# A change to a kernel

A Trainium2 kernel in raw Bass. Each change is traced through the code before it is run; then its result is given, and at the end why.

## The inputs

From the reference program:

~~~python
D_MODEL = 1024
BATCH = 1
SEQ = 256
DEPTH = 2
N_A_LAYERS = DEPTH // 2
N_B_LAYERS = DEPTH - N_A_LAYERS
RMS_EPS = 1e-6
RWKV_HEAD = 64
RWKV_HEADS = D_MODEL // RWKV_HEAD
LORA_DECAY = 64
LORA_AAA = 64
LORA_MV = 32
LORA_GATE = 160
LNX_EPS = 64e-5
ATT_HEAD = 64
HEADS_PER_GROUP = D_MODEL // ATT_HEAD
DILATED_GROUPS = ((128, 1), (512, 4), (2048, 16))
N_GROUPS = len(DILATED_GROUPS)
BLOCK = 128
ROPE_THETA = 10000.0
Q_WIDTH = N_GROUPS * HEADS_PER_GROUP * ATT_HEAD
O_WIDTH = HEADS_PER_GROUP * ATT_HEAD
D_FF = -(-8 * D_MODEL // (3 * 256)) * 256
kernel_name = "yoco_rwkv7_dilated_window_hybrid"
_drawn_inputs = setup_inputs
def setup_inputs(seed: int = 0) -> dict:
    key = jax.random.key(seed)
    ks = iter(jax.random.split(key, 64))
    D, NA, NB = D_MODEL, N_A_LAYERS, N_B_LAYERS
    nrm = lambda shape, scale: jax.random.normal(next(ks), shape, jnp.float32) * scale
    gain = lambda shape: 1.0 + nrm(shape, 0.02)
    return {
        "x": nrm((BATCH, SEQ, D), 1.0),
        "a_norm_g": gain((NA, D)),
        "a_mu": jax.random.uniform(next(ks), (NA, 6, D), jnp.float32),
        "a_w_r": nrm((NA, D, D), D ** -0.5),
        "a_w_k": nrm((NA, D, D), D ** -0.5),
        "a_w_v": nrm((NA, D, D), D ** -0.5),
        "a_w0": jax.random.uniform(next(ks), (NA, D), jnp.float32, -6.5, -1.5),
        "a_w1": nrm((NA, D, LORA_DECAY), D ** -0.5),
        "a_w2": nrm((NA, LORA_DECAY, D), 0.1 * LORA_DECAY ** -0.5),
        "a_a0": nrm((NA, D), 0.1),
        "a_a1": nrm((NA, D, LORA_AAA), D ** -0.5),
        "a_a2": nrm((NA, LORA_AAA, D), 0.5 * LORA_AAA ** -0.5),
        "a_v0": nrm((NA - 1, D), 0.1),
        "a_v1": nrm((NA - 1, D, LORA_MV), D ** -0.5),
        "a_v2": nrm((NA - 1, LORA_MV, D), 0.5 * LORA_MV ** -0.5),
        "a_g1": nrm((NA, D, LORA_GATE), D ** -0.5),
        "a_g2": nrm((NA, LORA_GATE, D), LORA_GATE ** -0.5),
        "a_k_k": 0.85 + nrm((NA, D), 0.05),
        "a_k_a": 1.0 + nrm((NA, D), 0.05),
        "a_r_k": -0.04 + nrm((NA, RWKV_HEADS, RWKV_HEAD), 0.02),
        "a_lnx_g": gain((NA, D)),
        "a_lnx_b": nrm((NA, D), 0.01),
        "a_w_o": nrm((NA, D, D), D ** -0.5),
        "kv_norm_g": gain((D,)),
        "w_kv": nrm((D, 2 * Q_WIDTH), D ** -0.5),
        "k_norm_g": gain((N_GROUPS, ATT_HEAD)),
        "b_norm_g": gain((NB, D)),
        "b_w_q": nrm((NB, D, Q_WIDTH), D ** -0.5),
        "b_q_norm_g": gain((NB, N_GROUPS, ATT_HEAD)),
        "b_w_o": nrm((NB, O_WIDTH, D), O_WIDTH ** -0.5),
        "f_norm_g": gain((DEPTH, D)),
        "f_w_gu": nrm((DEPTH, D, 2 * D_FF), D ** -0.5),
        "f_w_down": nrm((DEPTH, D_FF, D), D_FF ** -0.5),
    }
def setup_inputs(seed=0):
    import zlib
    import numpy as np
    out = dict(_drawn_inputs(seed))
    spreads = {}
    factors = {'a_w1': 8.0,
     'a_w2': 8.0,
     'a_lnx_g': 5.291,
     'a_lnx_b': 8.0,
     'kv_norm_g': 8.0,
     'k_norm_g': 8.0,
     'b_norm_g': 8.0,
     'b_q_norm_g': 8.0,
     'f_norm_g': 2.877}
    for name, (base, spread) in spreads.items():
        noise = np.random.default_rng([zlib.crc32(name.encode()), seed]).standard_normal(out[name].shape)
        drawn = base * np.exp(spread * noise) if base else spread * noise
        out[name] = __import__('jax').numpy.asarray(drawn.astype(out[name].dtype))
    for name, factor in factors.items():
        out[name] = (out[name] * factor).astype(out[name].dtype)
    return out
~~~

## The kernel

This version passes the check below. Parts that the changes do not touch are left out, as marked.

~~~python
import math
import numpy as np
import concourse.bass as bass
from concourse import mybir
from contextlib import ExitStack
F32 = mybir.dt.float32
I32 = mybir.dt.int32
F32R = mybir.dt.float32r
ALU = mybir.AluOpType
ACT = mybir.ActivationFunctionType
AX = mybir.AxisListType
P = 128
D, T = 1024, 256
KT, RT = D // P, T // P
HD = 64
LW, LG = 64, 160
FF = -(-8 * D // (3 * 256)) * 256
NF = FF // P
GROUPS = ((128, 1), (512, 4), (2048, 16))
NG = len(GROUPS)
KAPPA = math.exp(-0.5)
RMS_EPS, LNX_EPS = 1e-6, 64e-5
LEVELS = 7
NEG = -1e30
SCALE = HD ** -0.5
ROWS = ["mu0", "mu1", "mu2", "mu3", "mu4", "mu5", "w0", "a0", "k_k", "k_a", "r_k", "lnx_g", "lnx_b", "norm_g"]
NR = len(ROWS)
# ... lines 28 to 57 left out
CONSTS = constants()
CAT = {}
# ... lines 60 to 63 left out
NCONST = _at
def program(nc, ins, out):
    ctx = ExitStack()
    with ctx:
        def sb(name, shape, dt=F32):
            return ctx.enter_context(nc.sbuf_tensor(name, shape, dt))
        def sem(name):
            return ctx.enter_context(nc.semaphore(name))
        x = sb("x", [P, RT, D])
        cst = sb("cst", [P, NCONST])
        gain = sb("gain", [P, 2, D])
        rows = sb("rows", [P, D])
        par = sb("par", [P, KT, NR])
        omk = sb("omk", [P, KT])
        onec = sb("onec", [P, P])
        mhalf = sb("mhalf", [P, 16])
        small = sb("small", [P, 64])
        ring = sb("ring", [P, 6144])
        wmix = sb("wmix", [P, 4, KT * 256])
        WORK = 28000
        pg = sb("pg", [P, 2, NR + 1])
        pl = sb("pl", [P, 2, 2])
        wa2 = sb("wa2", [2 * LW, 256])
        g2s = sb("g2s", [P, 2, 256])
        gsm = sb("gsm", [P, 64])
        first = ExitStack()
        work = first.enter_context(nc.sbuf_tensor("work", [P, WORK], F32))
        def C(name):
            a, n = CAT[name]
            return cst[:, a:a + n]
        ident, halves = C("ident"), C("halves")
        class Carve:
            def __init__(self, at=0):
                self.at = at
            def take(self, size, pattern=None, **k):
                v = work[:, self.at:self.at + size]
                self.at += size
                assert self.at <= WORK, self.at
                return v.rearrange(pattern, **k) if pattern else v
        bank = [ctx.enter_context(nc.psum_tensor(f"bank{i}", [P, 512], F32)) for i in range(3)]
        wide = ctx.enter_context(nc.psum_tensor("wide", [P, 1024], F32))
        bank += [wide[:, 0:512], wide[:, 512:1024]]
        wide2 = ctx.enter_context(nc.psum_tensor("wide2", [P, 1024], F32))
        bank += [wide2[:, 0:512], wide2[:, 512:1024]]
        bank += [ctx.enter_context(nc.psum_tensor("bank7", [P, 512], F32))]
        bank = [b[:, :] for b in bank]
        names = {}
        def S(name):
            if name not in names:
                names[name] = sem(name)
            return names[name]
# ... lines 115 to 117 left out
        M = work[:, 0:8 * 512].rearrange("p (u m t) -> p u m t", u=8, m=4)
# ... lines 119 to 162 left out
        on = cg.take(512, "p (c n i) -> p c n i", c=2, n=2)
# ... lines 164 to 168 left out
        BLK = (slice(0, HD), slice(HD, P))
        NGRP = D // 256
        WO_BANKS = (0, 1, 5, 7)
        EARLY = 2
        MB, MK = (3, 4), (2, 5)
        first.close()
        second = ExitStack()
        def sb2(name, shape, dt=F32):
            return second.enter_context(nc.sbuf_tensor(name, shape, dt))
# ... lines 178 to 184 left out
        PASSES = ((0, 0), (0, 1), (1, 0))
        side = rows[:, 0:512].rearrange("p (m t) -> p m t", m=2)
        gsum, usum = rows[:, 512:768], rows[:, 768:1024]
        def gu_bank(b, m):
            return bank[4 + 2 * b + m]
# ... lines 190 to 193 left out
        second.close()
        def sbv(name, shape):
            h = sb(name, shape)
            return h[tuple(slice(0, n) for n in shape)]
        hkq = ctx.enter_context(nc.sbuf_tensor("hkq", [P, 2, 2, KT * T], F32R))
        kparts, qparts = (hkq[:, w, :, :].rearrange("p s (k t) -> p s k t", k=KT) for w in range(2))
        rot = sbv("rot", [P, 2, 2, RT, NG, HD])
        qkg = sbv("qkg", [P, 2, NG, HD])
        asq = sbv("asq", [P, 384])
        akn, am1, am2 = (sbv(n, [P, NG, 2, HD]) for n in ("akn", "am1", "am2"))
        used = 2 * 2 * KT * T + 8 * RT // 2 * NG * HD + 2 * NG * HD + 384 + 3 * NG * 2 * HD
        sb("to_hsp", [P, 2 * 2 * 3072 - used])
        oT = sbv("oT", [P, KT, T])
        once = sbv("once", [P, 4608])
        ahn, ahn2 = (once[:, w * RT * D:(w + 1) * RT * D].rearrange("p (r d) -> p r d", r=RT) for w in range(2))
        akr = once[:, 0:1536].rearrange("p (j n) -> p j n", j=4)
        pr1, pT0, pT1 = (once[:, 1536 + 1024 * i:2560 + 1024 * i].rearrange("p (h n) -> p h n", h=2) for i in range(3))
        pr0 = rows[:, :].rearrange("p (h n) -> p h n", h=2)
        turned_qk = sbv("turned_qk", [P, 2 * NG * T])
        kTt, qTt = (turned_qk[:, w * NG * T:(w + 1) * NG * T].rearrange("p (g t) -> p g t", g=NG) for w in range(2))
        Vs = sbv("Vs", [P, RT, 384])
        HALF = KT // 2 * NG * P
        UNITS, RAWS = 6, 3
        wpj = ctx.enter_context(nc.sbuf_tensor("wpj", [P, 2, 2, HALF], F32R))
        pr, pT = (pr0, pr1), (pT0, pT1)
        OUT_BANKS = (0, 1, 3, 2)
        SCORES = ((bank[2], bank[7]), (bank[3], bank[5]))
        OUT = (bank[4][:, 0:P], bank[6][:, 0:P])
        BLOCKS = [[(0, 0), (0, 1), (1, r), (2, r)] for r in range(RT)]
        def by_parity(part, j, r):
            return part[:, 4 * j:4 * j + 4, :].rearrange("p k (c h a) -> p k c h a", c=2, h=2)[:, :, :, r, :]
        def of_parity(b):
            return bank[b].rearrange("p (q a c) -> p q c a", q=4, c=2)
        QK = ((bank[2], bank[7]), (bank[3], bank[5]))
        rawh = [ring[:, i * HALF:(i + 1) * HALF] for i in range(RAWS)]
        asm = gsm
        MS, MV, RS = ([asm[:, a:a + 6] for a in at] for at in ((16, 40), (24, 52), (32, 58)))
        wo_v = wmix[:, :, :].rearrange("p a (b n) -> p (a b) n", n=D)
        s_ident, s_const, s_rows, s_lora = S("ident_loaded"), S("const_loaded"), S("rows_loaded"), S("lora_loaded")
        s_lora_g = S("lora_g_loaded")
        s_x = [S(f"x{r}_loaded") for r in range(RT)]
        s_gain = [S("gain0_loaded"), S("gain1_loaded")]
        s_wm = [S(f"wmix{i}_loaded") for i in range(4)]
        s_l2 = S("lora2_loaded")
        s_gu = [S(f"gate_up{i}_loaded") for i in range(2)]
        s_dn = [S(f"down{i}_loaded") for i in range(2)]
        s_raw = [S(f"projection_weights{i}_loaded") for i in range(RAWS)]
        s_wo, s_qkg, s_out = S("wo_loaded"), S("qk_gains_loaded"), S("stored")
        block = ctx.enter_context(nc.Block())
        @block.sync
        def _(sp):
            for r in range(RT):
                sp.dma_start(x[:, r, :], ins["x"][0][r * P:(r + 1) * P, :]).then_inc(s_x[r], 16)
            def load_gain(i, src):
                sp.dma_start(gain[:, i, :], src.partition_broadcast(P)).then_inc(s_gain[i], 16)
# ... lines 249 to 254 left out
            def load_mix(it):
# ... lines 256 to 273 left out
                sp.dma_start(wmix[:, 3, :].rearrange("p (n d) -> p n d", n=2),
                             wo_rows[0 if it is None else it]).then_inc(s_wm[3], 16)
            load_mix(None)
            load_gain(1, ins["f_norm_g"][0])
            for it in range(1, NGRP):
                load_mix(it)
            def load_ffn(layer, f, b, n, first):
                gu = ins["f_w_gu"][layer].rearrange("(k p) (m n) -> p m k n", p=P, m=2)
                if not first:
                    sp.wait_ge(S("dve_gu_lo"), n)
                for m in range(2):
                    sp.dma_start(raw[b][:, 0:2048].rearrange("p (k m n) -> p k m n", k=KT, m=2)[:, :, m, :],
                                 gu[:, m, :, bass.ds(f * P, P)]).then_inc(s_gu[b], 16)
                if not first:
                    sp.wait_ge(S("dve_dn_lo"), n)
                sp.dma_start(raw[b][:, 2048:3072], ins["f_w_down"][layer][bass.ds(f * P, P), :]).then_inc(s_dn[b], 16)
            def ffn(layer):
                base = layer * NF
                for b in range(2):
                    load_ffn(layer, b, b, None, True)
                with sp.Fori(1, NF // 2) as i:
                    for b in range(2):
                        done = i * 2 + (base + b - 1)
                        load_ffn(layer, i * 2 + b, b, done, False)
# ... lines 298 to 304 left out
            def load_half(p, u, fresh):
                if not fresh:
                    sp.wait_ge(S("dve_w_lo"), p * UNITS + (u + 1 - RAWS))
                c0 = p * P
                k0 = u % 2 * (KT // 2)
                for g in range(NG):
                    sp.dma_start(rawh[u % RAWS].rearrange("p (k g n) -> p k g n", g=NG, n=P)[:, :, g, :],
                                 srcs[u // 2][:, k0:k0 + KT // 2, g, bass.ds(c0, P)]).then_inc(s_raw[u % RAWS], 16)
            sp.wait_ge(S("dve_gu_lo"), NF)
            sp.wait_ge(S("dve_dn_lo"), NF)
# ... lines 315 to 320 left out
            for u in range(RAWS, UNITS):
                load_half(0, u, False)
            sp.dma_start(wo_v, ins["b_w_o"][0].rearrange("(k p) d -> p k d", p=P)).then_inc(s_wo, 16)
            with sp.Fori(1, KT) as p:
                for u in range(UNITS):
                    load_half(p, u, False)
            sp.wait_ge(S("dve_ahn"), 2 * RT)
            load_gain(0, ins["f_norm_g"][1])
            sp.wait_ge(S("dve_w_lo"), KT * UNITS)
            ffn(1)
            for r in range(RT):
# ... lines 332 to 335 left out
        def _(pe):
            def mm(o, a, b, start=True, stop=True):
                return pe.matmul(o, a, b, start=start, stop=stop)
            def keep_clock(n, b):
                for _ in range(n):
                    mm(bank[b][:, 0:P], ident, ident)
            def turn_rows(src, n0, tiles=range(RT)):
                for r in tiles:
                    pe.wait_ge(S(src[1]), n0 + r + 1)
                    for j in range(2):
                        for q in range(4):
                            k = 4 * j + q
                            m = pe.transpose(bank[2 * r + j][:, q * P:(q + 1) * P], src[0][:, r, k * P:(k + 1) * P], ident)
                        m.then_inc(S("pe_turned"), 1)
# ... lines 350 to 379 left out
            def project(b, i, src, name, quarters=range(4)):
                for n, k0 in ((v // 2, v % 2 * (KT // 2)) for v in quarters):
                    for k in range(k0, k0 + KT // 2):
                        w = wmix[:, i, :].rearrange("p (k n) -> p k n", k=KT)[:, k, n * P:(n + 1) * P]
                        m = mm(bank[b][:, n * T:(n + 1) * T], w, src[:, k, :], k == 0, k == KT - 1)
                if 3 in quarters:
                    m.then_inc(S(name), 1)
            def turn_output(it, chunks=range(2), b=2):
                pe.wait_ge(S("dve_on"), it * 2 + (chunks[-1] - 1))
                for n in range(2):
                    for c in chunks:
                        m = pe.transpose(bank[b][:, (2 * n + c) * P:(2 * n + c + 1) * P], on[:, c, n, :], ident)
                m.then_inc(S("pe_on"), 1)
            def product_o(it, tiles=range(RT), done=0):
                pe.wait_ge(S("dve_y"), it + done)
                if tiles[0] == 0:
                    pe.wait_ge(s_wm[3], it * 16)
                for r in tiles:
                    for j in range(2):
                        for n in range(2):
                            w = wmix[:, 3, :].rearrange("p (n d) -> p n d", n=2)[:, n, j * 512:(j + 1) * 512]
                            m = mm(bank[WO_BANKS[2 * r + j]], yT[:, n, r * P:(r + 1) * P], w, n == 0, n == 1)
                        m.then_inc(S("pe_wo"), 1)
            def group(it, behind=True, ahead=True):
                def next_keys(v):
                    if ahead:
                        if v == 0:
                            pe.wait_ge(s_wm[1], it * 16 + 32)
                        project(7, 1, xk, "pe_k", [v])
                    else:
                        keep_clock((4, 4, 4, 3)[v], 7)
# ... lines 411 to 520 left out
                def hcols(v, u):
                    return v[:, u * HD:(u + 1) * HD]
# ... lines 523 to 586 left out
                def gate_up(f, b, b_free=True):
                    pe.wait_ge(S("dve_gu_lo"), f + (base + 1))
                    if b_free:
                        pe.wait_ge(S("dve_us"), f + (base - 1))
                    for m_ in range(2):
                        o = gu_bank(b, m_)
                        for k in range(KT):
                            mm(o, gus[b][:, 0, k, m_, :], hparts[:, :, k, :], k == 0, False)
                            m = mm(o[:, 0:T], gus[b][:, 1, k, m_, :], hparts[:, 0, k, :], False, k == KT - 1)
                        m.then_inc(S("pe_gu"), 1)
                def down(f, b, first=False, last=False):
                    pe.wait_ge(S("dve_act"), f + (base + 1))
                    pe.wait_ge(S("dve_dn_lo"), f + (base + 1))
                    for r in range(RT):
                        for j in range(2):
                            for n, (sa_, sw) in enumerate(PASSES):
                                m = mm(bank[2 * r + j], asp[:, b, sa_, r * P:(r + 1) * P],
                                       dns[b][:, sw, j * 512:(j + 1) * 512], first and n == 0, last and n == 2)
                            if last:
                                m.then_inc(S("pe_sums"), 1)
                    if not last:
                        m.then_inc(S("pe_dn"), 1)
# ... lines 609 to 628 left out
            def turn_queries(r):
                pe.wait_ge(S("dve_ahn"), RT + r + 1)
                for j in range(2):
                    for q in range(4):
                        k = 4 * j + q
                        m = pe.transpose(bank[4 + 2 * r + j][:, q * P:(q + 1) * P], ahn2[:, r, k * P:(k + 1) * P], ident)
                    m.then_inc(S("pe_turned"), 1)
            def product_out(r, j, ks):
                for k in ks:
                    m = mm(bank[OUT_BANKS[2 * r + j]], oT[:, k, r * P:(r + 1) * P], wo_v[:, k, j * 512:(j + 1) * 512], k == 0, k == KT - 1)
                if KT - 1 in ks:
                    m.then_inc(S("pe_awo"), 1)
            def heads(p, b):
                def project_half(u, tiles=range(RT)):
                    what, h = u // 2, u % 2
                    src = qparts if what == 1 else kparts
                    pe.wait_ge(S("act_w_hi"), p * UNITS + (u + 1))
                    if b is None and what < 2:
                        pe.wait_ge(S("dve_aturned"), 4 * what + 4)
                    for r in tiles:
# ... lines 649 to 653 left out
                        for k in range(KT // 2):
                            for sh in range(2):
                                mm(bank[r][:, 0:384], src[:, sh, h * (KT // 2) + k, r * P:(r + 1) * P],
                                   wpj[:, h, 0, k * 384:(k + 1) * 384], h == 0 and k == 0 and sh == 0, False)
                    pe.wait_ge(S("dve_w_lo"), p * UNITS + (u + 1))
                    for r in tiles:
                        for k in range(KT // 2):
                            m = mm(bank[r][:, 0:384], src[:, 0, h * (KT // 2) + k, r * P:(r + 1) * P],
                                   wpj[:, h, 1, k * 384:(k + 1) * 384], False, h == 1 and k == KT // 2 - 1)
                        m.then_inc(S("pe_half"), 1)
                def turn_qk(w, r):
                    pe.wait_ge(S("dve_kr"), p * 4 + (2 * w + r + 1))
                    for g in range(NG):
                        m = pe.transpose(QK[w][r][:, g * P:(g + 1) * P], akr[:, 2 * w + r, g * P:(g + 1) * P], ident)
                    m.then_inc(S("pe_qkT"), 1)
                def scores(r):
                    if r == 0:
                        pe.wait_ge(S("act_qkT"), b * 4 + 4)
                        if b > 0:
                            pe.wait_ge(S("act_oT"), b * 2)
                    for g in range(NG):
                        keys, at = (slice(0, T), 0) if g == 0 else (slice(r * P, (r + 1) * P), (g + 1) * P)
                        n = keys.stop - keys.start
                        for h in range(2):
                            hp = slice(h * HD, (h + 1) * HD)
                            m = mm(SCORES[r][h][:, at:at + n], qTt[hp, g, r * P:(r + 1) * P], kTt[hp, g, keys])
                            if g == NG - 1:
                                m.then_inc(S("pe_s"), 1)
                def turn_p(r):
                    for h in range(2):
                        pe.wait_ge(S("dve_pn"), b * 4 + (2 * r + h + 1))
                        for j in range(4):
                            m = pe.transpose(SCORES[r][h][:, j * P:(j + 1) * P], pr[r][:, h, j * P:(j + 1) * P], ident)
                        m.then_inc(S("pe_pT"), 1)
                def weigh(r):
                    pe.wait_ge(S("act_pT"), b * 4 + (2 * r + 2))
                    for j, (g, s) in enumerate(BLOCKS[r]):
                        for h in range(2):
                            m = mm(OUT[r][h * HD:(h + 1) * HD, :], Vs[:, s, g * P + h * HD:g * P + (h + 1) * HD],
                                   pT[r][:, h, j * P:(j + 1) * P], j == 0, j == 3)
                    m.then_inc(S("pe_o2"), 1)
                A, B = p is not None, b is not None
                if not A:
                    scores(0)
                    scores(1)
                    pe.wait_ge(s_wo, 16)
                    pe.wait_ge(S("act_Vs"), 2 * KT)
                    pe.wait_ge(S("act_oT"), 2 * (KT - 1))
                    product_out(0, 0, range(KT - 1))
                    turn_p(0)
                    weigh(0)
                    product_out(0, 1, range(4))
                    turn_p(1)
                    product_out(0, 1, range(4, KT - 1))
                    weigh(1)
                    product_out(1, 0, range(2))
                    pe.wait_ge(S("act_oT"), 2 * KT)
                    product_out(0, 0, [KT - 1])
                    product_out(0, 1, [KT - 1])
                    product_out(1, 0, range(2, KT))
                    turn_rows((fhn, "dve_hn"), RT, [0])
                    product_out(1, 1, range(KT))
                    return
                if b is None:
                    project_half(0)
                    turn_queries(0)
# ... lines 720 to 740 left out
        def _(act):
            def A(o, i, f, **k):
                return act.activation(o, i, f, **k)
            def squares(n, scratch, rows_ready=None, count=0, tiles=range(RT)):
                for r in tiles:
                    if n == 0:
                        act.wait_ge(s_x[r], 16)
                    if rows_ready:
                        act.wait_ge(S(rows_ready), count + 2 * (r + 1))
                    if n or r:
                        act.wait_ge(S("act_ss"), n * RT + r)
                    A(scratch, x[:, r, :], ACT.Square, accum_out=small[:, r:r + 1]).then_inc(S("act_ss"), 1)
            squares(0, scratch0)
            act.wait_ge(S("pool_rs"), 2)
            A(hn[:, 1, :], x[:, 1, :], ACT.Copy, scale=small[:, 5:6]).then_inc(S("act_hn0"), 1)
            act.wait_ge(S("dve_par"), 1)
            for r in range(RT):
# ... lines 758 to 766 left out
            act.wait_ge(S("pe_lora"), 3)
            A(twa[LW:P, :], bank[1][LW:P, 0:T], ACT.Copy).then_inc(S("act_lora"), 1)
            def pgc(n, name):
                i = ROWS.index(name)
                return pg[:, n, i:i + 1]
            def square_output(it, c):
                act.wait_ge(S("dve_oc"), it * 2 + (c - 1))
                A(osq[:, c * T:(c + 1) * T], oc[:, c * T:(c + 1) * T], ACT.Square).then_inc(S("act_osq"), 1)
            def group(it, behind=True, ahead=True):
# ... lines 776 to 801 left out
                for c in range(2):
                    for h in range(2):
                        act.wait_ge(S("pe_mats"), it * 8 + (4 * c + h + 3))
                        A(M[:, 4 * c + h:4 * c + 4:2, 2:4, :], bank[MK[h]].rearrange("p (u m t) -> p u m t", u=2, m=2), ACT.Copy).then_inc(S("act_mats"), 1)
                act.wait_ge(S("pe_v"), it + 1)
                A(vT, bank[6], ACT.Copy).then_inc(S("act_v"), 1)
                act.wait_ge(S("pe_tk"), it + 1)
                A(kPn.rearrange("p n i -> p (n i)"), bank[4][:, 0:256], ACT.Copy)
                A(bPn.rearrange("p n i -> p (n i)"), bank[4][:, 256:512], ACT.Copy).then_inc(S("act_kn"), 1)
                if not ahead:
                    act.wait_ge(s_gu[0], 32)
                    A(wsp[:, 1, 0, 0:2048], raw[0][:, 0:2048], ACT.Copy).then_inc(S("act_gu_hi"), 1)
                    act.wait_ge(s_dn[0], 16)
                    A(wsp[:, 1, 0, 2048:3072], raw[0][:, 2048:3072], ACT.Copy).then_inc(S("act_dn_hi"), 1)
                act.wait_ge(S("pe_g"), it + 1)
                if behind:
                    act.wait_ge(S("dve_y"), it)
                A(gT, bank[5], ACT.Copy).then_inc(S("act_g"), 1)
                act.wait_ge(S("pe_tv"), it + 1)
                A(Vn.rearrange("p c n i -> p (c n i)"), bank[6], ACT.Copy).then_inc(S("act_vn"), 1)
                act.wait_ge(S("pe_z0"), it + 1)
                A(Zs, bank[6][:, 0:256], ACT.Copy).then_inc(S("act_z"), 1)
                lo, up = BLK
                for q in range(2):
                    act.wait_ge(S("pe_T"), it * 2 + q + 1)
                    A(Tc[lo, 4 * q:4 * q + 4, :], bank[4 + q][lo, 0:256].rearrange("p (u t) -> p u t", u=4), ACT.Copy).then_inc(S("act_T"), 1)
                for q in range(2):
                    act.wait_ge(S("pe_U"), it * 12 + 11 + q)
                    A(Us[lo, 4 * q:4 * q + 4, up], bank[2 + q][lo, 0:256].rearrange("p (u t) -> p u t", u=4), ACT.Copy).then_inc(S("act_U"), 1)
                for c in range(2):
                    if c == 1 and not ahead:
                        square_output(NGRP, 0)
                    if c == 1:
                        act.wait_ge(S("pe_z1"), it + 1)
                        A(Zs, bank[4][:, 0:256], ACT.Copy).then_inc(S("act_z"), 1)
                    act.wait_ge(S("pe_uu"), it * 2 + c + 1)
                    A(UUs[:, c, :, :].rearrange("p n i -> p (n i)"), bank[(1, 5)[c]][:, 0:256], ACT.Copy).then_inc(S("act_uu"), 1)
                if ahead:
                    square_output(it + 1, 0)
# ... lines 841 to 844 left out
            def ffn(layer):
                base = layer * NF
                def gu_hi(f, b, n):
                    act.wait_ge(s_gu[b], n * 32)
                    A(wsp[:, 1 - b, 0, 0:2048], raw[b][:, 0:2048], ACT.Copy).then_inc(S("act_gu_hi"), 1)
                def dn_hi(f, b, n, used=True):
                    act.wait_ge(s_dn[b], n * 16)
                    if used:
                        act.wait_ge(S("pe_dn"), f + (layer * (NF - 1) - 1))
                    A(wsp[:, 1 - b, 0, 2048:3072], raw[b][:, 2048:3072], ACT.Copy).then_inc(S("act_dn_hi"), 1)
                def sides(f, b, used=True):
                    for m_ in range(2):
                        act.wait_ge(S("pe_gu"), f * 2 + (2 * base + m_ + 1))
                        if used:
                            act.wait_ge(S("dve_us" if m_ else "dve_gs"), f + base)
                        A(side[:, m_, :], gu_bank(b, m_)[:, T:2 * T], ACT.Copy).then_inc(S("act_side"), 1)
                def silu(f, b):
                    act.wait_ge(S("dve_gs"), f + (base + 1))
                    A(sg[:, b, :], gsum, ACT.Silu).then_inc(S("act_sg"), 1)
                n0 = layer * (NF // 2)
                def rows_hi(r):
                    for j in range(2):
                        act.wait_ge(S("pe_turned"), (4, 16)[layer] + 2 * r + j + 1)
                        A(hparts[:, 0, 4 * j:4 * j + 4, r * P:(r + 1) * P],
                          bank[2 * r + j].rearrange("p (q t) -> p q t", q=4), ACT.Copy).then_inc(S("act_hsp"), 1)
                if layer == 0:
                    gu_hi(1, 1, n0 + 1)
# ... lines 872 to 882 left out
                def tile(f, b, n, n2, more=True, used=True):
                    sides(f, b, used or layer > 0)
                    if more:
                        gu_hi(f + 2, b, n2)
                    silu(f, b)
                    dn_hi(f + 1, 1 - b, n, used)
# ... lines 889 to 898 left out
            def rows_hi(parts, b0, n0):
                for i in range(4):
                    act.wait_ge(S("pe_turned"), n0 + i + 1)
                    r, j = i // 2, i % 2
                    A(by_parity(parts[:, 0], j, r), of_parity(b0 + i), ACT.Copy).then_inc(S("act_aturned"), 1)
            def half_hi(p, u, used=True):
                act.wait_ge(s_raw[u % RAWS], p * (32 * 3) + 16 * NG * (u // RAWS + 1))
                if used:
                    act.wait_ge(S("pe_half"), p * (2 * UNITS) + 2 * (u - 1))
                A(wpj[:, u % 2, 0, :], rawh[u % RAWS], ACT.Copy).then_inc(S("act_w_hi"), 1)
            half_hi(0, 0, False)
            half_hi(0, 1, False)
# ... lines 911 to 914 left out
            def heads(p, b, follow=True):
                def copy_raw(w, r):
                    act.wait_ge(S("pe_half"), p * (2 * UNITS) + (4 * w + r + 3))
                    A(akr[:, 2 * w + r, :], bank[r][:, 0:384], ACT.Copy).then_inc(S("act_raw"), 1)
                def square(w, r):
                    act.wait_ge(S("act_raw"), p * 4 + (2 * w + r + 1))
                    if b is not None or w or r:
                        act.wait_ge(S("dve_ass"), p * 4 + (2 * w + r))
                    A(asq, akr[:, 2 * w + r, :], ACT.Square).then_inc(S("act_asq"), 1)
                def probs(r, h):
                    i = 2 * r + h
                    act.wait_ge(S("dve_nm"), b * 4 + (i + 1))
                    A(pr[r][:, h, :], pr[r][:, h, :], ACT.Exp, bias=asm[:, 4 + i:5 + i], scale=SCALE,
                      accum_out=asm[:, 8 + i:9 + i]).then_inc(S("act_p"), 1)
                def copy_p(r, h):
                    act.wait_ge(S("pe_pT"), b * 4 + (2 * r + h + 1))
                    A(pT[r][:, h, :], SCORES[r][h], ACT.Copy).then_inc(S("act_pT"), 1)
                def copy_qk(w, dst):
                    for r in range(RT):
                        act.wait_ge(S("pe_qkT"), p * 4 + (2 * w + r + 1))
                        A(dst[:, :, r * P:(r + 1) * P], QK[w][r][:, 0:384].rearrange("p (g t) -> p g t", g=3),
                          ACT.Copy).then_inc(S("act_qkT"), 1)
                def copy_v(r):
                    act.wait_ge(S("pe_half"), p * (2 * UNITS) + (r + 11))
                    A(Vs[:, r, :], bank[r][:, 0:384], ACT.Copy).then_inc(S("act_Vs"), 1)
                def copy_o(r):
                    act.wait_ge(S("pe_o2"), b * 2 + (r + 1))
                    A(oT[:, b, :].rearrange("p (i c) -> p c i", c=2)[:, r, :], OUT[r], ACT.Copy).then_inc(S("act_oT"), 1)
                X, B = p is not None, b is not None
                if X and B: half_hi(p, 2)
                if B: probs(0, 0); probs(0, 1)
                if X: copy_raw(0, 0); copy_raw(0, 1); half_hi(p, 3); square(0, 0); square(0, 1)
                if B: probs(1, 0); probs(1, 1)
                if X: half_hi(p, 4)
                if B: copy_p(0, 0); copy_p(0, 1)
                if X: copy_raw(1, 0); copy_raw(1, 1); square(1, 0)
                if B: copy_o(0); copy_p(1, 0); copy_p(1, 1)
                if X: half_hi(p, 5); square(1, 1)
                if X and follow: half_hi(p + 1, 0)
                if B: copy_o(1)
                if X: copy_v(0); copy_qk(0, kTt); copy_v(1); copy_qk(1, qTt)
                if X and follow: half_hi(p + 1, 1)
            heads(0, None)
            for p in range(1, KT - 1):
                heads(p, p - 1)
            heads(KT - 1, KT - 2, follow=False)
            heads(None, KT - 1)
            ffn(1)
        @block.vector
        def _(dve):
            def tt(o, a, b, op):
                return dve.tensor_tensor(o, a, b, op)
            def stt(o, a, s, b, op0, op1):
                return dve.scalar_tensor_tensor(o, a, s, b, op0, op1)
            chain = S("dve_step")
            class Seq:
                def __init__(self, base=0):
                    self.n = base
                    self.per = 0
                    self.it = None
                def start(self, it, per):
                    self.it, self.per, self.k = it, per, 0
                def mark(self, m):
                    m.then_inc(chain, 1)
                    if self.it is None:
                        self.n += 1
                    else:
                        self.k += 1
                def sync(self):
                    if self.it is None:
                        dve.wait_ge(chain, self.n)
                    else:
                        dve.wait_ge(chain, self.it * self.per + (self.n + self.k))
                def end(self, count):
                    assert self.k == self.per, (self.k, self.per)
                    self.n += count * self.per
                    self.it = None
            q = Seq()
            def step(m):
                q.mark(m)
                q.sync()
            step(dve.memset(onec[:, :], 1.0))
            dve.memset(mhalf[:, :], -0.5).then_inc(S("dve_mhalf"), 1)
            def scale_rows(o, gi, count, r, name):
                dve.wait_ge(s_gain[gi], count)
                stt(o[:, r, :], x[:, r, :], small[:, 4 + r:5 + r], gain[:, gi, :], ALU.mult, ALU.mult).then_inc(S(name), 1)
            def norm(n, o, name, gi, count, tiles=range(RT)):
                for r in tiles:
                    dve.wait_ge(S("act_ss"), n * RT + r + 1)
                    dve.tensor_scalar(small[:, 2 + r:3 + r], small[:, r:r + 1], 1.0 / D, RMS_EPS, ALU.mult, ALU.add).then_inc(S("dve_ms"), 1)
                    dve.wait_ge(S("pool_rs"), n * RT + r + 1)
                    scale_rows(o, gi, count, r, name)
# ... lines 1007 to 1021 left out
            dve.wait_ge(S("dve_turned"), 2)
            def difference(k0):
                ks = slice(k0, k0 + KT // 2)
                dve.tensor_scalar(dT[:, ks, 0:1], hT[:, ks, 0:1], -1.0, None, ALU.mult)
                step(tt(dT[:, ks, 1:T], hT[:, ks, 0:T - 1], hT[:, ks, 1:T], ALU.subtract))
            def mix(i, dst, name, k0=0, n=KT):
                for k in range(k0, k0 + n):
                    m = stt(dst[:, k, :], dT[:, k, :], par[:, k, i:i + 1], hT[:, k, :], ALU.mult, ALU.add)
                m.then_inc(S(name), 1)
# ... lines 1031 to 1043 left out
            def pgc(n, name):
                i = ROWS.index(name)
                return pg[:, n, i:i + 1]
            def v4(a):
                return a.rearrange("p (q t) -> p q t", q=4)
            def flat(a):
                return a.rearrange("p n t -> p (n t)")
            def low_part(dst, src, hi, done):
                tt(dst, src, hi.bitcast(F32), ALU.subtract).then_inc(S(done), 1)
            def gu_lo(f, b, base):
                dve.wait_ge(S("act_gu_hi"), f + (base + 1))
                low_part(wsp[:, 1 - b, 1, 0:2048], raw[b][:, 0:2048], wsp[:, 1 - b, 0, 0:2048], "dve_gu_lo")
# ... lines 1056 to 1072 left out
            def gate_output(it, c=None):
                cut = slice(0, T) if c is None else slice(c * P, (c + 1) * P)
                b = 3 if c == 1 else 2
                dve.wait_ge(S("pe_on"), it + (c or 0))
                for n in range(2):
                    m = dve.tensor_scalar(yT[:, n, cut], bank[b].rearrange("p (n t) -> p n t", n=2)[:, n, cut], pl[:, n, 0:1], pl[:, n, 1:2], ALU.mult, ALU.add)
                step(m)
                y, bo, ga = yT[:, :, cut], *(v.rearrange("p (n t) -> p n t", n=2)[:, :, cut] for v in (bv, gT))
                step(tt(y, y, bo, ALU.add))
                tt(y, y, ga, ALU.mult).then_inc(S("dve_y"), 1)
            def add_output(it, quarters=range(4)):
                for i in quarters:
                    dve.wait_ge(S("pe_wo"), it * 4 + (i - 3))
                    xv_ = x[:, i // 2, (i % 2) * 512:(i % 2 + 1) * 512]
                    tt(xv_, bank[WO_BANKS[i]], xv_, ALU.add).then_inc(S("dve_xadd"), 1)
# ... lines 1088 to 1134 left out
                def turn_blocks(h):
                    dve.transpose(Tc[:, 4 * h:4 * h + 4, :].rearrange("p u t -> p (u t)"),
                                  Uc[:, 4 * h:4 * h + 4, :].rearrange("p u t -> p (u t)")).then_inc(S("dve_T"), 1)
# ... lines 1138 to 1191 left out
            def dn_lo(f, b, base):
                dve.wait_ge(S("act_dn_hi"), f + (base + 1))
                low_part(wsp[:, 1 - b, 1, 2048:3072], raw[b][:, 2048:3072], wsp[:, 1 - b, 0, 2048:3072], "dve_dn_lo")
            def half_lo(p, u):
                dve.wait_ge(S("act_w_hi"), p * UNITS + (u + 1))
                low_part(wpj[:, u % 2, 1, :], rawh[u % RAWS], wpj[:, u % 2, 0, :], "dve_w_lo")
            gate_output(NGRP, 0)
# ... lines 1199 to 1201 left out
            def add_out(i):
                dve.wait_ge(S("pe_awo"), i + 1)
                xv_ = x[:, i // 2, (i % 2) * 512:(i % 2 + 1) * 512]
                tt(xv_, bank[OUT_BANKS[i]], xv_, ALU.add).then_inc(S("dve_awo"), 1)
            def ffn(layer):
                base = layer * NF
                def rows_lo(r):
                    for j in range(2):
                        dve.wait_ge(S("act_hsp"), 4 * layer + 2 * r + j + 1)
                        part = [hparts[:, s_, 4 * j:4 * j + 4, r * P:(r + 1) * P] for s_ in range(2)]
                        low_part(part[1], bank[2 * r + j].rearrange("p (q t) -> p q t", q=4), part[0], "dve_hsp")
# ... lines 1213 to 1232 left out
                def product(f, b, later=True):
                    for m_, (total, done) in enumerate(((gsum, "dve_gs"), (usum, "dve_us"))):
                        dve.wait_ge(S("act_side"), f * 2 + (2 * base + m_ + 1))
                        if later:
                            dve.wait_ge(S("act_sg" if m_ == 0 else "dve_act"), f + base)
                        tt(total, gu_bank(b, m_)[:, 0:T], side[:, m_, :], ALU.add).then_inc(S(done), 1)
                    dve.wait_ge(S("act_sg"), f + (base + 1))
                    dve.wait_ge(S("dve_us"), f + (base + 1))
                    step(tt(am[:, :], sg[:, b, :], usum, ALU.mult))
                    step(dve.tensor_copy(asp[:, b, 0, :], am[:, :]))
                    low_part(asp[:, b, 1, :], am[:, :], asp[:, b, 0, :], "dve_act")
                def tile(f, b, more=True, later=True):
                    product(f, b, later)
                    if more:
                        gu_lo(f + 2, b, base)
                    dn_lo(f + 1, 1 - b, base)
# ... lines 1249 to 1265 left out
            def rows_lo(parts, b0, n0, tiles):
                for i in tiles:
                    dve.wait_ge(S("act_aturned"), n0 + i + 1)
                    r, j = i // 2, i % 2
                    part = [by_parity(parts[:, s_], j, r) for s_ in range(2)]
                    low_part(part[1], of_parity(b0 + i), part[0], "dve_aturned")
# ... lines 1272 to 1295 left out
            def heads(p, b, follow=True):
                def mean_squares(w, r):
                    j = 2 * w + r
                    dve.wait_ge(S("act_asq"), p * 4 + (j + 1))
                    dve.tensor_reduce(MS[j % 2], asq.rearrange("p (g d) -> p g d", g=6), AX.X, ALU.add).then_inc(S("dve_ass"), 1)
                    dve.wait_ge(S("dve_ass"), p * 4 + (j + 1))
                    dve.tensor_scalar(MV[j % 2], MS[j % 2], 1.0 / HD, RMS_EPS, ALU.mult, ALU.add).then_inc(S("dve_av"), 1)
                def norm_rotate(w, r):
                    j = 2 * w + r
                    dve.wait_ge(S("pool_ars"), p * 4 + (j + 1))
                    rs = RS[j % 2].rearrange("p (g o) -> p g o", o=1).broadcast_to([P, 6, HD])
                    tt(akn.rearrange("p g h d -> p (g h) d"), akr[:, j, :].rearrange("p (g d) -> p g d", g=6),
                       rs, ALU.mult).then_inc(S("dve_kn"), 1)
                    dve.wait_ge(S("dve_kn"), p * 4 + (j + 1))
                    cosb = rot[:, w, 0, r, :, :].rearrange("p g (o d) -> p g o d", o=1).broadcast_to([P, NG, 2, HD])
                    q.mark(tt(am1[:, :, :, :], akn[:, :, :, :], cosb, ALU.mult))
                    for c, d in ((0, 32), (32, 0)):
                        sinb = rot[:, w, 1, r, :, c:c + 32].rearrange("p g (o d) -> p g o d", o=1).broadcast_to([P, NG, 2, 32])
                        m = tt(am2[:, :, :, c:c + 32], akn[:, :, :, d:d + 32], sinb, ALU.mult)
                    step(m)
                    tt(akr[:, j, :], am1.rearrange("p g h d -> p (g h d)"), am2.rearrange("p g h d -> p (g h d)"), ALU.add).then_inc(S("dve_kr"), 1)
                def mask_max(r, h):
                    i = 2 * r + h
                    dve.wait_ge(S("pe_s"), b * 4 + (i + 1))
                    dve.memset(asm[:, 48 + i:49 + i], 0.0)
                    dve.tensor_tensor_reduce(pr[r][:, h, :], SCORES[r][h], C(f"mask{r}"), 1.0, 3.0 * NEG, ALU.add, ALU.max,
                                             asm[:, i:i + 1]).then_inc(S("dve_sm"), 1)
                    dve.wait_ge(S("dve_sm"), b * 4 + (i + 1))
                    dve.tensor_scalar(asm[:, 4 + i:5 + i], asm[:, i:i + 1], -SCALE, None, ALU.mult).then_inc(S("dve_nm"), 1)
                def normalise(r):
                    dve.wait_ge(S("act_p"), b * 4 + (2 * r + 2))
                    dve.reciprocal(asm[:, 12 + 2 * r:14 + 2 * r], asm[:, 8 + 2 * r:10 + 2 * r]).then_inc(S("dve_rden"), 1)
                    dve.wait_ge(S("dve_rden"), b * 2 + (r + 1))
                    for h in range(2):
                        i = 2 * r + h
                        dve.tensor_scalar(pr[r][:, h, :], pr[r][:, h, :], asm[:, 12 + i:13 + i], None, ALU.mult).then_inc(S("dve_pn"), 1)
                X, B = p is not None, b is not None
                if B: mask_max(0, 0); mask_max(0, 1)
                if X and B: half_lo(p, 2)
                if B: normalise(0)
                if B: mask_max(1, 0); mask_max(1, 1)
                if X: mean_squares(0, 0); half_lo(p, 3)
                if X: mean_squares(0, 1)
                if B: normalise(1)
                if X: half_lo(p, 4)
                if X: norm_rotate(0, 0); norm_rotate(0, 1); half_lo(p, 5)
                if X: mean_squares(1, 0); mean_squares(1, 1); norm_rotate(1, 0); norm_rotate(1, 1)
                if X and follow: half_lo(p + 1, 0); half_lo(p + 1, 1)
            heads(0, None)
            for p in range(1, KT - 1):
                heads(p, p - 1)
            heads(KT - 1, KT - 2, follow=False)
            heads(None, KT - 1)
            ffn(1)
        @block.gpsimd
        def _(pool):
            pool.wait_ge(S("dve_mhalf"), 1)
            def root(dst, src, n):
                return pool.tensor_tensor(dst, src, mhalf[:, 0:n], ALU.pow)
            def norm_root(n):
                for r in range(RT):
                    pool.wait_ge(S("dve_ms"), n * RT + r + 1)
                    root(small[:, 4 + r:5 + r], small[:, 2 + r:3 + r], 1).then_inc(S("pool_rs"), 1)
# ... lines 1359 to 1386 left out
ROW_INPUTS = ["a_mu", "a_w0", "a_a0", "a_k_k", "a_k_a", "a_r_k", "a_lnx_g", "a_lnx_b", "a_norm_g"]
INS = ["x", "a_w_r", "a_w_k", "a_w_v", "a_w1", "a_w2", "a_a1", "a_a2", "a_g1", "a_g2", "a_w_o", "kv_norm_g", "w_kv", "k_norm_g",
       "b_norm_g", "b_w_q", "b_q_norm_g", "b_w_o", "f_norm_g", "f_w_gu", "f_w_down"]
def kernel(**inputs):
# ... lines 1391 to 1396 left out
    for name in INS + ["const", "rows"]:
# ... lines 1398 to 1401 left out
        args[name] = nc.dram_tensor(f"in_{name}", a.shape, mybir.dt.from_np(a.dtype), kind="ExternalInput").ap()
    out = nc.dram_tensor("out", (1, T, D), F32, kind="ExternalOutput").ap()
# ... lines 1404 to 1407 left out
~~~

## The check

Each version is built for the chip and then run in the instruction-level simulator with its race detector on. The run must end, and the outputs must be finite and agree with the reference within bounds. A version can fail by a data race, a semaphore race, a deadlock, NaN or inf, wrong values, a read of memory that it has not written, or a refusal by the build. The simulator fills memory that was never written with NaN and refuses most reads of bytes that still belong to an earlier tile.

## Change 1, to the kernel above

~~~diff
--- before.py
+++ after.py
@@ -79,7 +79,10 @@
         mhalf = sb("mhalf", [P, 16])
         small = sb("small", [P, 64])
         ring = sb("ring", [P, 6144])
-        wmix = sb("wmix", [P, 4, KT * 256])
+        raws = ExitStack()
+        wmix = raws.enter_context(nc.sbuf_tensor("wmix", [P, 4, KT * 256], F32))
+        raws.close()
+        wmix_low = sb("wmix_low", [P, KT, D], F32R)
         WORK = 28000
         pg = sb("pg", [P, 2, NR + 1])
         pl = sb("pl", [P, 2, 2])
@@ -203,7 +206,7 @@
         akn, am1, am2 = (sbv(n, [P, NG, 2, HD]) for n in ("akn", "am1", "am2"))
         used = 2 * 2 * KT * T + 8 * RT // 2 * NG * HD + 2 * NG * HD + 384 + 3 * NG * 2 * HD
         sb("to_hsp", [P, 2 * 2 * 3072 - used])
-        oT = sbv("oT", [P, KT, T])
+        oT = ctx.enter_context(nc.sbuf_tensor("oT", [P, KT, T], F32R))
         once = sbv("once", [P, 4608])
         ahn, ahn2 = (once[:, w * RT * D:(w + 1) * RT * D].rearrange("p (r d) -> p r d", r=RT) for w in range(2))
         akr = once[:, 0:1536].rearrange("p (j n) -> p j n", j=4)
@@ -229,6 +232,17 @@
         asm = gsm
         MS, MV, RS = ([asm[:, a:a + 6] for a in at] for at in ((16, 40), (24, 52), (32, 58)))
         wo_v = wmix[:, :, :].rearrange("p a (b n) -> p (a b) n", n=D)
+        oT_lo = ctx.enter_context(nc.sbuf_tensor("oT_lo", [P, KT, T], F32R))
+        wpj_flat = wpj[:, :, :, :].rearrange("p a b n -> p (a b n)")
+        UNIT_AT = ((0, 0, 2), (0, 2, 3), (0, 5, 3), (1, 0, 3), (1, 3, 3), (1, 6, 2))
+        wo_hi = [h.rearrange("p (k n) -> p k n", n=512) for h in (
+            hkq[:, 1, 0, 1024:2048], *(wpj_flat[:, 1536 * i:1536 * (i + 1)] for i in range(4)), hkq[:, 0, 1, 0:1024])]
+        def wo_part(i, of):
+            j, k0, n = UNIT_AT[i]
+            return of[:, k0:k0 + n, j * 512:(j + 1) * 512]
+        def wo_at(j, k):
+            i = next(i for i, (j_, k0, n) in enumerate(UNIT_AT) if j_ == j and k0 <= k < k0 + n)
+            return i, wo_hi[i][:, k - UNIT_AT[i][1], :]
         s_ident, s_const, s_rows, s_lora = S("ident_loaded"), S("const_loaded"), S("rows_loaded"), S("lora_loaded")
         s_lora_g = S("lora_g_loaded")
         s_x = [S(f"x{r}_loaded") for r in range(RT)]
@@ -635,7 +649,12 @@
                     m.then_inc(S("pe_turned"), 1)
             def product_out(r, j, ks):
                 for k in ks:
-                    m = mm(bank[OUT_BANKS[2 * r + j]], oT[:, k, r * P:(r + 1) * P], wo_v[:, k, j * 512:(j + 1) * 512], k == 0, k == KT - 1)
+                    unit, high = wo_at(j, k)
+                    pe.wait_ge(S("dve_wo_lo"), unit + 1)
+                    o, cut = bank[OUT_BANKS[2 * r + j]], slice(r * P, (r + 1) * P)
+                    mm(o, oT[:, k, cut], high, k == 0, False)
+                    mm(o, oT_lo[:, k, cut], high, False, False)
+                    m = mm(o, oT[:, k, cut], wmix_low[:, k, j * 512:(j + 1) * 512], False, k == KT - 1)
                 if KT - 1 in ks:
                     m.then_inc(S("pe_awo"), 1)
             def heads(p, b):
@@ -670,7 +689,7 @@
                     if r == 0:
                         pe.wait_ge(S("act_qkT"), b * 4 + 4)
                         if b > 0:
-                            pe.wait_ge(S("act_oT"), b * 2)
+                            pe.wait_ge(S("dve_oT"), b * 2)
                     for g in range(NG):
                         keys, at = (slice(0, T), 0) if g == 0 else (slice(r * P, (r + 1) * P), (g + 1) * P)
                         n = keys.stop - keys.start
@@ -696,9 +715,8 @@
                 if not A:
                     scores(0)
                     scores(1)
-                    pe.wait_ge(s_wo, 16)
                     pe.wait_ge(S("act_Vs"), 2 * KT)
-                    pe.wait_ge(S("act_oT"), 2 * (KT - 1))
+                    pe.wait_ge(S("dve_oT"), 2 * (KT - 1))
                     product_out(0, 0, range(KT - 1))
                     turn_p(0)
                     weigh(0)
@@ -707,7 +725,7 @@
                     product_out(0, 1, range(4, KT - 1))
                     weigh(1)
                     product_out(1, 0, range(2))
-                    pe.wait_ge(S("act_oT"), 2 * KT)
+                    pe.wait_ge(S("dve_oT"), 2 * KT)
                     product_out(0, 0, [KT - 1])
                     product_out(0, 1, [KT - 1])
                     product_out(1, 0, range(2, KT))
@@ -940,9 +958,15 @@
                 def copy_o(r):
                     act.wait_ge(S("pe_o2"), b * 2 + (r + 1))
                     A(oT[:, b, :].rearrange("p (i c) -> p c i", c=2)[:, r, :], OUT[r], ACT.Copy).then_inc(S("act_oT"), 1)
+                def wo_high(i, freed):
+                    act.wait_ge(s_wo, 16)
+                    act.wait_ge(S("pe_half"), freed)
+                    A(wo_hi[i], wo_part(i, wo_v), ACT.Copy).then_inc(S("act_wo_hi"), 1)
                 X, B = p is not None, b is not None
+                if not X: wo_high(3, 2 * UNITS * KT)
                 if X and B: half_hi(p, 2)
                 if B: probs(0, 0); probs(0, 1)
+                if not X: wo_high(4, 2 * UNITS * KT); wo_high(5, 2 * UNITS * KT)
                 if X: copy_raw(0, 0); copy_raw(0, 1); half_hi(p, 3); square(0, 0); square(0, 1)
                 if B: probs(1, 0); probs(1, 1)
                 if X: half_hi(p, 4)
@@ -951,9 +975,11 @@
                 if B: copy_o(0); copy_p(1, 0); copy_p(1, 1)
                 if X: half_hi(p, 5); square(1, 1)
                 if X and follow: half_hi(p + 1, 0)
+                if X and not follow: wo_high(0, 2 * UNITS * p + 8)
                 if B: copy_o(1)
                 if X: copy_v(0); copy_qk(0, kTt); copy_v(1); copy_qk(1, qTt)
                 if X and follow: half_hi(p + 1, 1)
+                if X and not follow: wo_high(1, 2 * UNITS * p + 10); wo_high(2, 2 * UNITS * p + 10)
             heads(0, None)
             for p in range(1, KT - 1):
                 heads(p, p - 1)
@@ -1329,18 +1355,32 @@
                     for h in range(2):
                         i = 2 * r + h
                         dve.tensor_scalar(pr[r][:, h, :], pr[r][:, h, :], asm[:, 12 + i:13 + i], None, ALU.mult).then_inc(S("dve_pn"), 1)
+                def out_lo(r):
+                    dve.wait_ge(S("act_oT"), b * 2 + (r + 1))
+                    hi, lo = (v[:, b, :].rearrange("p (i c) -> p c i", c=2)[:, r, :] for v in (oT, oT_lo))
+                    low_part(lo, OUT[r], hi, "dve_oT")
+                def wo_low(i):
+                    dve.wait_ge(S("act_wo_hi"), i + 1)
+                    low_part(wo_part(i, wmix_low), wo_part(i, wo_v), wo_hi[i], "dve_wo_lo")
                 X, B = p is not None, b is not None
                 if B: mask_max(0, 0); mask_max(0, 1)
+                if not X: wo_low(3)
                 if X and B: half_lo(p, 2)
                 if B: normalise(0)
                 if B: mask_max(1, 0); mask_max(1, 1)
+                if not X: wo_low(4)
                 if X: mean_squares(0, 0); half_lo(p, 3)
                 if X: mean_squares(0, 1)
                 if B: normalise(1)
                 if X: half_lo(p, 4)
                 if X: norm_rotate(0, 0); norm_rotate(0, 1); half_lo(p, 5)
+                if not X: wo_low(5)
+                if B: out_lo(0)
                 if X: mean_squares(1, 0); mean_squares(1, 1); norm_rotate(1, 0); norm_rotate(1, 1)
+                if X and not follow: wo_low(0)
+                if B: out_lo(1)
                 if X and follow: half_lo(p + 1, 0); half_lo(p + 1, 1)
+                if X and not follow: wo_low(1); wo_low(2)
             heads(0, None)
             for p in range(1, KT - 1):
                 heads(p, p - 1)
~~~

### Trace

1. The diff, in order.
- `wmix` moves to a stack `raws` closed at once, and `wmix_low` [P, 8, 1024] F32R follows it.
- `oT` becomes F32R, and `oT_lo` [P, 8, 256] F32R is new.
- `UNIT_AT`, `wo_hi`, `wo_part` and `wo_at` map six pieces of the output weight onto `hkq` and `wpj`.
- PE: `product_out` makes three F32R matmuls per k and waits on `dve_wo_lo`. Three `act_oT` waits become `dve_oT`, and the `s_wo` wait goes.
- ACT: `wo_high` is added in the last two passes.
- DVE: `out_lo` is added for every b, and `wo_low` in the last two passes.

2. Do `wmix` and `wmix_low` alias harmfully? 4 x 2048 and 8 x 1024 floats are both 32768 bytes, so the closed allocation gives its start to the next one. `work` is likewise used by name after `first.close()`. `wo_v` views the bytes as k, n with n = 1024, the layout of `wmix_low`, so `low_part(wo_part(i, wmix_low), wo_part(i, wo_v), wo_hi[i], ...)` works in place, element on element. Nothing else writes `wmix_low`.

3. Space, bytes per partition. Persistent without `cst`: 8192 + 8192 + 4096 + 448 + 32 + 512 + 64 + 256 + 24576 + 32768 + 120 + 16 + 1024 + 2048 + 256 = 82600. Last phase: 49152 to the end of `to_hsp`, `oT` 8192, `once` 18432, `turned_qk` 6144, `Vs` 3072, `wpj` 24576, `oT_lo` 8192, together 117760. The total is 200360 plus `cst`. The Trainium skill's SBUF page gives about 208 KiB usable, which leaves about 12,500 for `cst`. The old peak, with `work` at 112000, left about 18,200. `constants` is partly left out, so the sum cannot be closed; two 512-wide masks and a 128-wide identity are 4608 of it.

4. Units. The k ranges are 0-1, 2-4, 5-7 for j = 0 and 0-2, 3-5, 6-7 for j = 1, so each k is covered once. Sizes are 1024, four of 1536, and 1024, matching 2, 3 and 2 rows of 512. `wpj_flat` has 6144 = 4 x 1536.

5. Are the homes free when ACT writes? `pe_half` rises by 12 per pass, 2 per unit.
- Unit 0 takes `hkq[:, 1, 0, 1024:2048]`, high query parts of k 4-7, last read by projection unit 3. At p = 7 the wait is 84 + 8 = 92, exactly after unit 3.
- Units 1 and 2 take `wpj[:, 0]`, last used by projection unit 4; the wait is 94.
- Units 3 and 4 take `wpj[:, 1]` and unit 5 takes `hkq[:, 0, 1, 0:1024]`; the wait is 96, after everything.
DVE's earlier writes of low halves are ordered too, because PE waited on `dve_w_lo` before the matmul that raised `pe_half`.

6. Order of the halves. ACT makes units 0, 1, 2 in the pass p = 7 and 3, 4, 5 in the final one; DVE follows the same order. `wo_low(i)` waits `act_wo_hi` at i + 1, so ACT's read of that piece precedes the overwrite. Other pieces are disjoint. ACT waited on `s_wo` 16, which carries to DVE and PE through the chain and replaces PE's removed wait.

7. `out_lo(r)` reads `OUT[r]` in bank 4 or 6 after `act_oT` at 2b + r + 1, so ACT has finished reading. It has one PSUM and one SBUF input, within the PSUM rule. May PE overwrite that bank too early? The next scores wait `dve_oT` at 2b, which covers both low parts of b - 1, and the next `weigh` is behind them. At the end `dve_oT` 16 precedes `gate_up`.

8. Does `out_lo(0)` block DVE? It follows `half_lo(p, 5)`, which waits for `half_hi(p, 5)`, and ACT issues that after `copy_o(0)`. The awaited copy is ahead already. For `out_lo(1)`, `copy_o(1)` stands behind `square(1, 1)`, needing `dve_ass` 4p + 3, already raised by `mean_squares(1, 0)`, and behind `half_hi(p + 1, 0)`, needing `pe_half` 12p + 10, reached with `half_lo(p, 4)`. `weigh(1)` needs `dve_pn`, from `normalise(1)` earlier. PE's interleaving is left out, but no pass-p projection needs `half_lo(p + 1, ...)`, the only low part now behind `out_lo(1)`.

9. Pass p = 7: `wo_low(0)` needs `wo_high(0)`, which needs 92. `wo_low(1)` and `wo_low(2)` need ACT past `copy_qk`, which depends on `dve_kr`, raised earlier. No cycle.

10. Final pass. ACT: unit 3, probs 0, units 4 and 5, probs 1, then copies. DVE: masks 0, low 3, normalise 0, masks 1, low 4, normalise 1, low 5, `out_lo(0)`, `out_lo(1)`. PE's first product, k 0-6, needs `dve_oT` 14 and `dve_wo_lo` 3, both from the previous pass. `product_out(0, 1, range(4))` reaches k = 3, unit 4, needing 5; low 4 depends on probs 0, masks and `scores`, all ahead on PE. k = 6 needs 6; low 5 sits behind `normalise(1)`, itself needing only scores and probs. `turn_p(1)` needs `normalise(1)`. `dve_oT` 16 comes after `weigh(1)`. Everything advances.

11. Accumulation: start is true only on k = 0's first matmul; banks 0, 1, 3 and 2 hold one group each, and `weigh` uses 4 and 6. Banks 3 and 2 are entered after `weigh(1)`, which waited for `act_pT`. The sum is high-high, low-high and high-low, as in `PASSES`; both operands are F32R everywhere, and the dropped low-low term is small.

12. Does `ffn(1)` overwrite live pieces? With `wsp` as 2 x 2 x 3072 floats at the phase start (inferred from `to_hsp`; the declaration is left out), unit 5 is floats 2048-3072, the high down slot of `wsp[:, 0]`, and unit 0 is 5120-6144, its low down slot. Both are written for tile 1, in `tile(0, ...)` after `product`/`silu`, which need `pe_gu` from a PE matmul behind all `product_out`. The gate-up slots touch neither unit. `hparts` in that layout begins at `oT`: the early write for r = 0 takes columns 0-127, while `product_out(1, 1)` reads 128-255. `oT_lo` starts at 109568, far above. Whether `fhn` or scratch reaches `wpj` at 84992 is in omitted lines; the known pieces end at or below it.

13. Shapes: `out_lo` uses the same `(i c)` split for `oT` and `oT_lo`, and reads `OUT[r]` whole, 128 elements each. `oT_lo[:, k, cut]` is read only after `dve_oT` covers k.

14. No fault appears on printed lines. The riskiest access is the in-place `wo_low` over `wo_v` with its high part in freed `wpj`; `act.wait_ge(S("pe_half"), freed)` and `dve.wait_ge(S("act_wo_hi"), i + 1)` close it. Remaining doubts are the size of `cst` and the omitted FFN allocations. The forecast is a pass.

Verdict before the run: it passes the check (chance of passing: 84 in 100).

### Result

The version passed the check. It also gave the right result on a Trainium2 chip.

## Why change 1 passed

A near version failed with a data race:

~~~text
RaceCondition: Single-core race (core 0)
READ(ring_low) without proper synchronization with prior op WRITE(ring) that updates gate_up1_loaded to 368, but this READ only waited on gate_up1_loaded >= 352. The prior op is SDMA packets on HWDGE queue of SP (qSPDynamicHW) engines 0,1,2,3,4,5,6,7,8,9,10,11,12,13,14,15 (#260 on engine 0).
Prior Instruction I-303 :  SP DMACopy out=[dt.float32@ring_set+3072:[[6144, 128], [256, 8], [1, 128]]] in=[dt.float32@in_f_w_gu_set+5767296:[[5632, 128], [720896, 8], [1, 128]]] queue=qSPDynamicHW mode=Copy oob_is_err=True cce_op=AluOpType.bypass single_packet=False ant_dge_precooked=True  update:S[gate_up1_loaded]+=16
[cut]
~~~

From that version to this one (the hunks that bear on the fault; 3 others are left out):

~~~diff
--- before.py
+++ after.py
@@ -79,9 +79,8 @@
         mhalf = sb("mhalf", [P, 16])
         small = sb("small", [P, 64])
+        ring = sb("ring", [P, 6144])
         raws = ExitStack()
-        ring = raws.enter_context(nc.sbuf_tensor("ring", [P, 6144], F32))
         wmix = raws.enter_context(nc.sbuf_tensor("wmix", [P, 4, KT * 256], F32))
         raws.close()
-        ring_low = sb("ring_low", [P, 6144], F32R)
         wmix_low = sb("wmix_low", [P, KT, D], F32R)
         WORK = 28000
@@ -234,13 +233,15 @@
         MS, MV, RS = ([asm[:, a:a + 6] for a in at] for at in ((16, 40), (24, 52), (32, 58)))
         wo_v = wmix[:, :, :].rearrange("p a (b n) -> p (a b) n", n=D)
-        wo_h0 = ctx.enter_context(nc.sbuf_tensor("wo_h0", [P, 2048], F32R))
-        oT_lo = ring_low[:, RAWS * HALF:RAWS * HALF + 1536].rearrange("p (k t) -> p k t", k=6)
-        oT_lo2 = ctx.enter_context(nc.sbuf_tensor("oT_lo2", [P, 2, T], F32R))
+        oT_lo = ctx.enter_context(nc.sbuf_tensor("oT_lo", [P, KT, T], F32R))
         wpj_flat = wpj[:, :, :, :].rearrange("p a b n -> p (a b n)")
-        wo_hi = [h.rearrange("p (k n) -> p k n", k=4) for h in (wo_h0[:, :], *(wpj_flat[:, 2048 * i:2048 * i + 2048] for i in range(3)))]
-        def wo_part(j, half, of=None):
-            return (wo_v if of is None else of)[:, 4 * half:4 * half + 4, j * 512:(j + 1) * 512]
-        def oT_low(k):
-            return oT_lo[:, k, :] if k < 6 else oT_lo2[:, k - 6, :]
+        UNIT_AT = ((0, 0, 2), (0, 2, 3), (0, 5, 3), (1, 0, 3), (1, 3, 3), (1, 6, 2))
+        wo_hi = [h.rearrange("p (k n) -> p k n", n=512) for h in (
+            hkq[:, 1, 0, 1024:2048], *(wpj_flat[:, 1536 * i:1536 * (i + 1)] for i in range(4)), hkq[:, 0, 1, 0:1024])]
+        def wo_part(i, of):
+            j, k0, n = UNIT_AT[i]
+            return of[:, k0:k0 + n, j * 512:(j + 1) * 512]
+        def wo_at(j, k):
+            i = next(i for i, (j_, k0, n) in enumerate(UNIT_AT) if j_ == j and k0 <= k < k0 + n)
+            return i, wo_hi[i][:, k - UNIT_AT[i][1], :]
         s_ident, s_const, s_rows, s_lora = S("ident_loaded"), S("const_loaded"), S("rows_loaded"), S("lora_loaded")
         s_lora_g = S("lora_g_loaded")
@@ -649,10 +650,10 @@
             def product_out(r, j, ks):
                 for k in ks:
-                    pe.wait_ge(S("dve_wo_lo"), 2 * j + k // 4 + 1)
+                    unit, high = wo_at(j, k)
+                    pe.wait_ge(S("dve_wo_lo"), unit + 1)
                     o, cut = bank[OUT_BANKS[2 * r + j]], slice(r * P, (r + 1) * P)
-                    high, low = wo_hi[2 * j + k // 4][:, k % 4, :], wo_part(j, k // 4, wmix_low)[:, k % 4, :]
                     mm(o, oT[:, k, cut], high, k == 0, False)
-                    mm(o, oT_low(k)[:, cut], high, False, False)
-                    m = mm(o, oT[:, k, cut], low, False, k == KT - 1)
+                    mm(o, oT_lo[:, k, cut], high, False, False)
+                    m = mm(o, oT[:, k, cut], wmix_low[:, k, j * 512:(j + 1) * 512], False, k == KT - 1)
                 if KT - 1 in ks:
                     m.then_inc(S("pe_awo"), 1)
@@ -1358,16 +1358,16 @@
                 def out_lo(r):
                     dve.wait_ge(S("act_oT"), b * 2 + (r + 1))
-                    cut = oT_low(b).rearrange("p (i c) -> p c i", c=2)[:, r, :]
-                    low_part(cut, OUT[r], oT[:, b, :].rearrange("p (i c) -> p c i", c=2)[:, r, :], "dve_oT")
-                def wo_low(j, half):
-                    dve.wait_ge(S("act_wo_hi"), 2 * j + half + 1)
-                    low_part(wo_part(j, half, wmix_low), wo_part(j, half), wo_hi[2 * j + half], "dve_wo_lo")
+                    hi, lo = (v[:, b, :].rearrange("p (i c) -> p c i", c=2)[:, r, :] for v in (oT, oT_lo))
+                    low_part(lo, OUT[r], hi, "dve_oT")
+                def wo_low(i):
+                    dve.wait_ge(S("act_wo_hi"), i + 1)
+                    low_part(wo_part(i, wmix_low), wo_part(i, wo_v), wo_hi[i], "dve_wo_lo")
                 X, B = p is not None, b is not None
                 if B: mask_max(0, 0); mask_max(0, 1)
-                if not X: wo_low(1, 0)
+                if not X: wo_low(3)
                 if X and B: half_lo(p, 2)
                 if B: normalise(0)
                 if B: mask_max(1, 0); mask_max(1, 1)
-                if not X: wo_low(1, 1)
+                if not X: wo_low(4)
                 if X: mean_squares(0, 0); half_lo(p, 3)
                 if X: mean_squares(0, 1)
~~~

The easiest place to break is the home of the low halves of `oT`. Here `oT_lo` is a tensor of its own, [P, KT, T], outside `ring`.

In the near version `oT_lo` was `ring_low[:, RAWS * HALF:RAWS * HALF + 1536]`, floats 4608 to 6144 of the bytes of `ring`. The SP queue starts `ffn(1)` after `dve_w_lo` reaches `KT * UNITS` = 48 (and `dve_ahn`). Its first loads carry `first=True`, so they wait for nothing that shows `product_out` has finished. The named DMA starts at `ring_set+3072`, eight runs of 128 at step 256, so its last two runs (4608 and 4864) fall inside `oT_lo`. Its source offset 5767296 is 1024 x 5632 + 128: layer 1, tile 1. Layer 0 leaves `gate_up1_loaded` at 11 x 32 = 352, and this DMA raises it to 368. The message names only the READ of `ring_low`; likely it is a `product_out` matmul of the last pass.

The deciding rule, from the message and the code: a DMA write must be ordered with reads of the same bytes, and no wait did that. Separate bytes remove the need. The weight pieces in `hkq` and `wpj` are held by `act.wait_ge(S("pe_half"), freed)`.

The trace in hindsight. The forecast was right. Steps 5 to 7 decided it, with step 12's placing of `oT_lo` at 109568. No step traced SP's early `ffn(1)` loads, the near version's hazard; with `oT_lo` outside `ring` they meet nothing of it.

Step 8 is false in "the only low part now behind `out_lo(1)`": in the pass p = 7, `wo_low(1)` and `wo_low(2)` stand behind it too. Step 9 covers them and finds no cycle.

Step 3 could not size `cst`; the build settles that it fits. Step 12 inferred the layout of `wsp` and `hparts` and left `fhn` and scratch open, all on left-out lines. The pass, and the right result on the chip, show that no harm came of them.

To carry over. When a new operand is parked in a buffer that DMAs refill, check what the refilling queue waits for, above all loads marked as first, against the last read of the operand. If nothing orders them, only separate bytes make it safe.
